# A change to a kernel

A Trainium2 kernel in raw Bass. Each change is traced through the code before it is run; then its result is given, and at the end why.

## The inputs

From the reference program:

~~~python
D_MODEL = 2048
BATCH = 1
SEQ = 512
DEPTH = 1
HEAD_DIM = 128
GDN_HEADS = 8
GDN_WIDTH = GDN_HEADS * HEAD_DIM
GDN_CONV = 4
GDN_CHUNK = 64
MOBA_HEADS = 8
MOBA_WIDTH = MOBA_HEADS * HEAD_DIM
MOBA_BLOCK = 256
MOBA_TOPK = 3
MOBA_QCHUNK = 32
ROPE_THETA = 10000.0
EPS = 1e-6
N_BRANCH = 2
SPLIT_SIZES = [3 * GDN_WIDTH, GDN_WIDTH, GDN_HEADS, GDN_HEADS,
               3 * MOBA_WIDTH, MOBA_WIDTH, N_BRANCH * D_MODEL]
SPLIT_POINTS = [int(s) for s in np.cumsum(SPLIT_SIZES)[:-1]]
IN_COLS = int(sum(SPLIT_SIZES))
kernel_name = "hybrid_gdn_moba_gated_merge"
_drawn_inputs = setup_inputs
def setup_inputs(seed: int = 0) -> dict:
    key = jax.random.key(seed)
    ks = jax.random.split(key, 14)
    f32 = jnp.float32
    x = jax.random.normal(ks[0], (BATCH, SEQ, D_MODEL), f32)
    norm_w = 1.0 + 0.02 * jax.random.normal(ks[1], (DEPTH, D_MODEL), f32)
    w_in = jax.random.normal(ks[2], (DEPTH, D_MODEL, IN_COLS), f32) * D_MODEL ** -0.5
    gdn_conv_w = jax.random.normal(ks[3], (DEPTH, GDN_CONV, 3 * GDN_WIDTH), f32) * GDN_CONV ** -0.5
    gdn_a_log = jnp.log(jax.random.uniform(ks[4], (DEPTH, GDN_HEADS), f32, 1.0, 16.0))
    dt = jnp.exp(jax.random.uniform(ks[5], (DEPTH, GDN_HEADS), f32, np.log(1e-3), np.log(1e-1)))
    gdn_dt_bias = dt + jnp.log(-jnp.expm1(-dt))
    gdn_norm_w = 1.0 + 0.02 * jax.random.normal(ks[6], (DEPTH, HEAD_DIM), f32)
    moba_q_norm_w = 1.0 + 0.02 * jax.random.normal(ks[7], (DEPTH, HEAD_DIM), f32)
    moba_k_norm_w = 1.0 + 0.02 * jax.random.normal(ks[8], (DEPTH, HEAD_DIM), f32)
    w_out_gdn = jax.random.normal(ks[9], (DEPTH, GDN_WIDTH, D_MODEL), f32) * GDN_WIDTH ** -0.5
    w_out_moba = jax.random.normal(ks[10], (DEPTH, MOBA_WIDTH, D_MODEL), f32) * MOBA_WIDTH ** -0.5
    w_o = jax.random.normal(ks[11], (DEPTH, D_MODEL, D_MODEL), f32) * D_MODEL ** -0.5
    return {"x": x, "norm_w": norm_w, "w_in": w_in, "gdn_conv_w": gdn_conv_w,
            "gdn_a_log": gdn_a_log, "gdn_dt_bias": gdn_dt_bias, "gdn_norm_w": gdn_norm_w,
            "moba_q_norm_w": moba_q_norm_w, "moba_k_norm_w": moba_k_norm_w,
            "w_out_gdn": w_out_gdn, "w_out_moba": w_out_moba, "w_o": w_o}
def setup_inputs(seed=0):
    import zlib
    import numpy as np
    out = dict(_drawn_inputs(seed))
    spreads = {}
    factors = {'norm_w': 5.157, 'gdn_norm_w': 8.0, 'moba_q_norm_w': 8.0, 'moba_k_norm_w': 8.0}
    for name, (base, spread) in spreads.items():
        noise = np.random.default_rng([zlib.crc32(name.encode()), seed]).standard_normal(out[name].shape)
        drawn = base * np.exp(spread * noise) if base else spread * noise
        out[name] = __import__('jax').numpy.asarray(drawn.astype(out[name].dtype))
    for name, factor in factors.items():
        out[name] = (out[name] * factor).astype(out[name].dtype)
    return out
~~~

## The kernel

This version passes the check below. Parts that the changes do not touch are left out, as marked.

~~~python
from contextlib import ExitStack
import numpy as np
import concourse.bass as bass
from concourse import mybir
F32 = mybir.dt.float32
F32R = mybir.dt.float32r
ALU = mybir.AluOpType
ACT = mybir.ActivationFunctionType
AX_X = mybir.AxisListType.X
P = 128
D = 2048
T = 512
NT = T // P
KT = D // P
H = 8
# ... lines 16 to 33 left out
COLS = 512
UK = 2
UNIT = UK * COLS
RINGS = 4
SLOT_A, SLOT_B, SLOT_C = range(3)
NP = 7
P11, P12, PS1, PS2, PS4, PS3, P22 = range(NP)
SOURCE = (SLOT_A, SLOT_C, SLOT_B, SLOT_B, SLOT_C, SLOT_A, SLOT_C)
PAIR = (0, 1, 2, 0, 2, 0, 1)
FRESH = (True, True, True, False, False, False, True)
G_QUADS, Y_QUADS, W_QUADS = 4, 4, 2
Y0, YB, W0 = G_QUADS, G_QUADS + 2, G_QUADS + Y_QUADS
NQ = W0 + W_QUADS
BLOCK_E, BLOCK_ROW, BLOCK_COL = (0, 2, 1, 0), (0, 0, 1, 1), (0, 1, 1, 0)
BLOCK_PRODUCT = (P12, PS4, PS3, P22)
LEAD = RINGS
def ku(q):
    return 2 if Y0 <= q < W0 else 4
def unit(q, p=0, j=0):
    return sum(NP * ku(i) for i in range(q)) + p * ku(q) + j
def ended(q, p):
    return unit(q, p, ku(q) - 1) + 1
def formed(q, i, j):
    return sum(4 * ku(b) for b in range(q)) + i * ku(q) + j + 1
def op_loads(q, j, slot, nth):
    quads = sum(j < ku(b) for b in range(q))
    before = (1, N1 // RING, 1)[slot]
    return 16 * (before + (2, 1, 3)[slot] * quads + nth + 1)
def place(n):
    for q in range(NQ):
        if n < unit(q + 1):
            p, j = divmod(n - unit(q), ku(q))
# ... lines 66 to 71 stand in the diff
           (OF_MERGED, PS1): 20, (OF_MERGED, PS3): 21, (OF_MERGED, PS2): 22, (OF_MERGED, PS4): 23}
PART_FREE = ((ended(3, P11), ended(3, P11), ended(3, P12), ended(3, P12), ended(3, PS3), ended(3, PS3), ended(3, P22)),
             (ended(3, PS1), ended(3, PS1), ended(3, PS2), ended(3, PS2), ended(3, P22), ended(5, PS1), ended(5, PS4)))
HI_AT = {unit(3, PS3, 0): (OF_A, P11), unit(3, PS3, 1): (OF_A, P12), unit(3, PS3, 2): (OF_A, PS1),
         unit(3, P22, 0): (OF_A, PS2), unit(4, P11, 0): (OF_A, PS4), unit(4, P11, 1): (OF_A, PS3),
         unit(4, P12, 1): (OF_A, P22),
         unit(4, PS4, 0): (OF_B, P11), unit(4, PS4, 1): (OF_B, P12), unit(4, PS3, 0): (OF_B, PS1),
         unit(4, PS3, 1): (OF_B, PS2), unit(4, P22, 0): (OF_B, PS4), unit(5, PS3, 0): (OF_B, PS3),
         unit(5, P22, 1): (OF_B, P22)}
(C_ID, C_TRIU, C_DMASK, C_CMASK, C_STRICT, C_M16, C_L32, C_L64) = range(8)
NCONST = 8
(HC_G, HC_CG, HC_B, HC_NB, HC_NBE, HC_KD, HC_GL) = range(7)
NHC = 7
RING = 4
R_CONV, R_GW, R_QW, R_KW = 0, 96, 97, 98
SEMS = """
 ident_loaded consts rope_loaded nw_loaded rows_loaded rows_T rows_ready
 x_loaded0 x_loaded1 x_loaded2 x_loaded3 x_rstd x_scaled_a x_scaled_b
 x_T x_hi x_lo w16_loaded w16_hi w16_lo ba_mm ba_copied ba_step hc_set sets
 raw_loaded0 raw_loaded1 raw_loaded2 raw_loaded3
 hi_ready lo_ready win_done win_evac
 hcol cgrow_mm cg_arg cg_eg cg_dt cg_dts
 conv clampd sig silu sqd sq_hi sq_lo ss_mm rn_ln rn norm
 kT_mm kdec kk_mm kkd qk_mm qkd qdec UT_mm Ln LT_mm Ud Ld X1 L32m L64m
 n1_mm L2 U2 n2_mm X2 L4 U4 n3_mm X4 L8 n4_mm X8 ma_mm Y XT mb_mm X
 vT_mm vb ks_mm vbk vn_mm vn st_mm st o_mm o_sq o_hi o_lo o_ss o_ln o_rn o_1 o_2 o_out
 zclamp zsig zs
 b_sq b_hi b_lo b_ss b_ln b_rn b_n b_cos b_sinlo b_sinhi b_rope bvT_mm bvT
# ... lines 100 to 106 stand in the diff
    xs = x[0]
    outs = out[0]
    w_in3 = w_in[0].rearrange("(k p) c -> p k c", p=P)
    wg3 = w_out_gdn[0].rearrange("(k p) c -> p k c", p=P)
    wm3 = w_out_moba[0].rearrange("(k p) c -> p k c", p=P)
    wo3 = w_o[0].rearrange("(k p) c -> p k c", p=P)
    o_dram = nc.dram_tensor("branch_outputs", (2 * H, P, T), F32, kind="Internal").ap()
    g_dram = nc.dram_tensor("gates", (G_QUADS, 4, P, 2 * COLS), F32, kind="Internal").ap()
    own_dram = nc.dram_tensor("row_sums", (4, P, 8, HALF), F32, kind="Internal").ap()
    m_dram = nc.dram_tensor("branch_a", (2, 4, P, 2 * COLS), F32, kind="Internal").ap()
    ctx = ExitStack()
    with ctx:
        def sb(name, shape, dt=F32, at=ctx):
            return at.enter_context(nc.sbuf_tensor(name, shape, dt))
        s = {n: ctx.enter_context(nc.semaphore(n)) for n in SEMS}
        bank = [ctx.enter_context(nc.psum_tensor(f"bank{i}", [P, 512], F32)) for i in range(8)]
        PJ = bank[0:2]
        G0, G1, G2 = bank[2:5]
        A0, A1, A2 = bank[5:8]
        def sb_both(name, shape, at):
            rounded = ExitStack()
            r = sb(name + "_r", shape, F32R, at=rounded)
            rounded.close()
            return sb(name, shape, at=at), r
        h_hi32, h_hi = sb_both("h_hi", [P, KT, T], ctx)
        h_lo32, h_lo = sb_both("h_lo", [P, KT, T], ctx)
        late = ExitStack()
# ... lines 134 to 138 left out
        E = [sb(f"e_block{i}", [P, 2, COLS], at=late) for i in range(3)]
# ... lines 140 to 246 left out
        def merged_hi_plane(p):
            return {P11: region(h_hi, 0, 0), P12: region(h_hi, 1, 0), PS1: S[:, 0, 0], PS2: S[:, 1, 0], PS4: S[:, 1, 1],
                    PS3: region(h_hi, 0, 1), P22: region(h_hi, 1, 1)}[p]
        def merged_lo_plane(p):
            return {P11: S[:, 2, 0], P12: S[:, 2, 1], PS1: S[:, 0, 1], PS2: region(h_lo, 0, 0), PS4: region(h_lo, 1, 0),
                    PS3: region(h_lo, 0, 1), P22: region(h_lo, 1, 1)}[p]
        def merged_f32(p):
            return {P11: region(h_lo32, 0, 0), P12: region(h_lo32, 1, 0), PS1: region(h_hi32, 1, 1),
                    PS2: region(h_lo32, 0, 0), PS4: region(h_lo32, 1, 0), PS3: region(h_lo32, 0, 1),
                    P22: region(h_lo32, 1, 1)}[p]
        def left(q, p, k, t):
# ... lines 258 to 263 left out
            if p in (PS1, PS2, PS4):
                i = (PS1, PS2, PS4).index(p)
                return sums(i, 0)[:, k, tok], sums(i, 1)[:, k, tok]
            kh, th = {P11: (0, 0), P12: (1, 0), PS3: (0, 1), P22: (1, 1)}[p]
# ... lines 268 to 284 left out
        def flat(e):
            return e[:].rearrange("p t c -> p (t c)")
# ... lines 287 to 289 left out
        e_stored = (s["e_stored0"], s["e_stored1"], s["e_stored2"])
        gate_loaded = (s["gate_loaded0"], s["gate_loaded1"])
        x_res = (s["x_res0"], s["x_res1"], s["x_res2"])
        def stored(q, i):
            return 16 * ((2 * q + 1, q + 1, q + 1, 2 * q + 2)[i])
        block = ctx.enter_context(nc.Block())
        @block.sync
        def _(sp):
# ... lines 298 to 325 left out
            sp.dma_start(alog, gdn_a_log.broadcast_to([P, H])).then_inc(s["rows_loaded"], 16)
            sp.dma_start(dtb, gdn_dt_bias.broadcast_to([P, H])).then_inc(s["rows_loaded"], 16)
            load(1, 1, w_in3[:, :, STRIPES[1][1]:STRIPES[1][1] + P])
            sp.dma_start(cst[:], consts[:, C_ID + 1:, :]).then_inc(s["consts"], 16)
            for w in range(2, RING):
                load(w, w, w_in3[:, :, STRIPES[w][1]:STRIPES[w][1] + P])
            sp.wait_ge(s["x_T"], 4 * NT)
            sp.dma_start(cossin[:], rope).then_inc(s["rope_loaded"], 16)
            for w in range(RING, NW):
                slot_free(w)
                load(w, w % RING, w_in3[:, :, STRIPES[w][1]:STRIPES[w][1] + P])
            with sp.Fori(1, H) as i:
                head_loads(i)
            def load_op(q, slot, nth, kb, cb, j):
                sp.dma_start(ops[:, slot, j, :].rearrange("p (k c) -> p k c", k=UK), right(q, kb, cb, j))\
                    .then_inc(op_loaded[slot][j], 16)
            def load_first(q):
                for j in range(ku(q)):
                    if q == 0:
                        sp.wait_ge(s["win_done"], N1 - 3 + j // 2)
                    else:
                        sp.wait_ge(s["op_lo"], unit(q - 1, PS3, min(j, ku(q - 1) - 1)) + 1)
                    load_op(q, SLOT_A, 0, 0, 0, j)
            def load_second(q):
                for j in range(ku(q)):
                    if q == 0:
                        sp.wait_ge(s["win_done"], N1 - 1 + j // 2)
# ... lines 353 to 359 stand in the diff
                    if q == 0:
                        sp.wait_ge(s["win_done"], N1 - 1 + j // 2)
# ... lines 362 to 368 stand in the diff
                    sp.wait_ge(s["t_formed"], formed(q, 0, j))
                    sp.wait_ge(s["op_lo"], unit(q, P11, j) + 1)
                    load_op(q, SLOT_A, 1, 0, 1, j)
            def load_again_c(q, nth):
                for j in range(ku(q)):
                    if nth == 1:
                        sp.wait_ge(s["op_lo"], unit(q, P12, j) + 1)
                    else:
                        sp.wait_ge(s["op_lo"], unit(q, PS4, j) + 1)
                        sp.wait_ge(s["t_formed"], formed(q, 2, j))
                    load_op(q, SLOT_C, nth, 1, 2 - nth, j)
            def load_gate(q, i):
                b = 4 * (q - Y0) + i
                if b < 2:
                    sp.wait_ge(s["t_formed"], formed(Y0 - 1, 3, 3))
                    sp.wait_ge(s["op_lo"], unit(Y0 - 1, P22, 3) + 1)
                else:
# ... lines 386 to 394 stand in the diff
                e = BLOCK_E[i]
                if i == 3:
                    sp.wait_ge(e_stored[e], stored(q - 2, 0))
                elif q == W0:
                    sp.wait_ge(s["yT_mm"], 4 + (4, 3, 2)[e])
                else:
                    sp.wait_ge(e_stored[e], stored(q - 3, (3, 2, 1)[e]))
                sp.dma_start(E[e][:], token_block(xs, q, i)).then_inc(x_res[e], 16)
            def quad_loads(q):
                if q >= W0:
                    load_x(q, 0)
                load_again_a(q)
                load_again_c(q, 1)
                if Y0 <= q < W0:
                    load_gate(q, 0)
                    load_gate(q, 1)
                if q == Y0 - 1:
                    sp.wait_ge(s["pe_unit"], ended(q, PS1))
                    sp.wait_ge(s["o_out"], 16 * H)
                    sp.dma_start(stage(0), o_dram[0:H].rearrange("k p t -> p k t")).then_inc(s["stage_a"], 16)
                if q >= W0:
                    load_x(q, 2)
                    load_x(q, 1)
                    load_x(q, 3)
                load_again_c(q, 2)
                if Y0 <= q < W0:
                    load_gate(q, 2)
# ... lines 422 to 425 left out
                if q == Y0 - 1:
                    sp.wait_ge(s["pe_unit"], ended(q, PS4))
                    sp.wait_ge(s["ob_out"], 16 * H)
                    sp.dma_start(stage(1), o_dram[H:].rearrange("k p t -> p k t")).then_inc(s["stage_b"], 16)
# ... lines 430 to 435 left out
            def load_own(i, dst, sem):
                sp.wait_ge(s["own_stored"], 16 * 4)
# ... lines 438 to 441 left out
            load_own(0, sums32(0), s["stage_a"])
# ... lines 443 to 445 left out
            load_own(1, sums32(1), s["stage_b"])
# ... lines 447 to 452 left out
        def _(pool):
# ... lines 454 to 479 left out
                pool.tensor_tensor(q4(lm[2]), q4(Ln), over(plane(C_L64)), ALU.mult).then_inc(s["L64m"], 1)
                if h is last:
                    store_own(1)
                    store_own(2)
                    store_own(3)
                pool.wait_ge(s["rope_loaded"], 16)
                for c, r in ((0, kr), (1, qr)):
                    pool.wait_ge(s["b_n"], 2 * h + c + 1)
                    pool.wait_ge(s["s_mm"], 4 * h)
                    pool.tensor_tensor(r[:], pt[:, c, :], cos, ALU.mult).then_inc(s["b_cos"], 1)
                pool.wait_ge(s["o_2"], h + 1)
                pool.dma_start(o_dram[bass.ds(h, 1)].rearrange("o p t -> p (o t)"), o1[:]).then_inc(s["o_out"], 16)
            last = H - 1
            def store_own(i):
                pool.wait_ge(s["a_step"], (3, 5, 7, 10)[i])
                pool.dma_start(own_dram[i], own).then_inc(s["own_stored"], 16)
            head(0, None)
            with pool.Fori(1, H - 1) as i:
                head(i, i - 1)
            head(last, last - 1)
            pool.wait_ge(s["ob"], H)
            pool.dma_start(o_dram[2 * H - 1], pr1[:]).then_inc(s["ob_out"], 16)
            def store_block(q, i):
                e = BLOCK_E[i]
                if q < Y0:
                    pool.wait_ge(s["g_sig"], 3 * (4 * q + i) + 3)
                    pool.dma_start(g_dram[q, i], flat(E[e])).then_inc(e_stored[e], 16)
# ... lines 507 to 513 stand in the diff
                for i in range(4):
                    store_block(q, i)
            for e in range(3):
                pool.wait_ge(e_stored[e], stored(NQ - 3, (3, 2, 1)[e]))
        @block.tensor
        def _(pe):
            def products(slot, k0, k1):
                for k in range(k0, k1):
                    c = slice(k * P, (k + 1) * P)
                    pe.matmul(PJ[slot % 2][:], w_hi[slot % 2][:, c], h_hi[:, k, :], start=(k == 0), stop=False,
                              skip_group_check=True)
                    pe.matmul(PJ[slot % 2][:], w_hi[slot % 2][:, c], h_lo[:, k, :], start=False, stop=False,
                              skip_group_check=True)
                    mm = pe.matmul(PJ[slot % 2][:], w_lo[slot][:, c], h_hi[:, k, :], start=False, stop=(k == KT - 1),
                                   skip_group_check=True)
                if k1 == KT:
                    mm.then_inc(s["win_done"], 1)
            def products_half(slot, half):
                tok = slice(half * T // 2, (half + 1) * T // 2)
                for k in range(KT):
                    c = slice(k * P, (k + 1) * P)
                    pe.matmul(PJ[slot % 2][:, tok], w_hi[slot % 2][:, c], h_hi[:, k, tok], start=(k == 0), stop=False)
                    pe.matmul(PJ[slot % 2][:, tok], w_hi[slot % 2][:, c], h_lo[:, k, tok], start=False, stop=False)
                    mm = pe.matmul(PJ[slot % 2][:, tok], w_lo[slot][:, c], h_hi[:, k, tok], start=False,
                                   stop=(k == KT - 1))
                return mm
            def window(n, slot, k0, k1):
                if k0 == 0:
# ... lines 542 to 845 left out
            def product_waits(q, p):
                if p == P11:
# ... lines 848 to 852 left out
                elif p == P12:
# ... lines 854 to 863 left out
                elif p == PS2:
# ... lines 865 to 870 left out
                    pe.wait_ge(s["c_add"], 2 * 4 * q + 2)
            def left_waits(q, p):
                if q == 0 and p in (PS1, PS2, PS4, PS3):
                    pe.wait_ge(s["a_lo"], p - 1)
                elif q in (Y0, YB, W0):
                    pe.wait_ge(s["a_lo"], 4 + NP * (Y0, YB, W0).index(q) + p + 1)
            def product_unit(q, p, j):
                n = unit(q, p, j)
                if j == 0:
                    product_waits(q, p)
                    left_waits(q, p)
                pe.wait_ge(s["op_lo"], n + 1)
                kn = UK * ku(q)
                for t in range(2):
                    if n == 0 and t == 1:
                        pe.wait_ge(s["win_evac"], N1)
                    ps = bank[2 * PAIR[p] + t]
                    for kk in range(UK):
                        k = UK * j + kk
                        c = slice(kk * COLS, (kk + 1) * COLS)
                        a_hi, a_lo = left(q, p, k, t)
                        pe.matmul(ps[:], a_hi, ring_hi[:, n % RINGS, c], start=(FRESH[p] and k == 0), stop=False,
                                  skip_group_check=True)
                        pe.matmul(ps[:], a_hi, ring_lo[:, n % RINGS, c], start=False, stop=False,
                                  skip_group_check=True)
                        mm = pe.matmul(ps[:], a_lo, ring_hi[:, n % RINGS, c], start=False, stop=(k == kn - 1),
                                       skip_group_check=True)
# ... lines 898 to 904 stand in the diff
                    for d in range(4):
                        mm = pe.transpose(bank[6 + d // 2][:, (d % 2) * HALF + t * P:(d % 2) * HALF + (t + 1) * P],
                                          e[:, t * COLS + d * P:t * COLS + (d + 1) * P], ident[:])
                mm.then_inc(s["yT_mm"], 1)
            def attention_tail(n):
                if n == 0:
                    scores(last, 0)
                elif n == 1:
                    scores(last, 1)
                elif n == 2:
                    pTs(last, 0)
                    scores(last, 2)
                elif n == 3:
                    pTs(last, 1)
                    scores(last, 3)
                elif n == 4:
                    pTs(last, 2)
                elif n == 5:
                    pTs(last, 3)
                elif n == 6:
                    pv(last)
            for n in range(N_UNITS):
                q, p, j = place(n)
                product_unit(q, p, j)
# ... lines 929 to 935 stand in the diff
            loaded = (s["raw_loaded0"], s["raw_loaded1"], s["raw_loaded2"], s["raw_loaded3"])
            act.preload_act_table_set("natural_log_exp_and_others")
            def split(n, slot, at):
                if not (isinstance(n, int) and n < 2):
                    act.wait_ge(s["win_done"], n - 1)
                act.wait_ge(loaded[slot], 16 * at)
                act.activation(w_hi[slot % 2][:], raw[slot][:], ACT.Copy).then_inc(s["hi_ready"], 1)
            def split_at(n):
                split(n, n % RING, n // RING + 1)
            def sigmoid(ap, sem, n):
                act.activation(ap, ap, ACT.Exp, scale=-1.0).then_inc(sem, 1)
                act.wait_ge(sem, n + 1)
                act.activation(ap, ap, ACT.Ln, bias=1.0).then_inc(sem, 1)
                act.wait_ge(sem, n + 2)
                act.activation(ap, ap, ACT.Exp, scale=-1.0).then_inc(sem, 1)
            def evac(h, w):
                name = STRIPES[w][0]
                act.wait_ge(s["win_done"], h * NW + w + 1)
                if not (isinstance(h, int) and h == 0):
                    if name in ("gk", "gq"):
                        act.wait_ge(s["norm"], 2 * h + w - 1)
                    elif name == "gv":
                        act.wait_ge(s["silu"], 3 * h)
                    elif name == "gz":
                        act.wait_ge(s["o_2"], h)
                    elif name == "bk":
                        act.wait_ge(s["pv_mm"], h)
# ... lines 963 to 1177 left out
            def op_hi(n):
                q, p, j = place(n)
                if n < LEAD:
                    act.wait_ge(s["ma_mm"], 3 * H)
                else:
                    act.wait_ge(s["pe_unit"], n - LEAD + 1)
                if p in (P11, P12, PS4):
                    act.wait_ge(op_loaded[SOURCE[p]][j], op_loads(q, j, SOURCE[p], (P11, P12, PS4).index(p) // 2))
                else:
                    act.wait_ge(s["t_formed"], formed(q, (PS1, PS2, PS3, P22).index(p), j))
                act.activation(ring_hi[:, n % RINGS, :], ops[:, SOURCE[p], j, :], ACT.Copy).then_inc(s["op_hi"], 1)
            head(last, last - 1)
            def copy_out(q, p):
                e = {P11: 0, PS1: 1, PS2: 2, PS3: 0}[p]
                act.wait_ge(s["pe_unit"], ended(q, p))
                if p == PS3:
                    if q < YB:
                        act.wait_ge(e_stored[0], stored(q, 0))
                    else:
                        act.wait_ge(s["yT_mm"], 4 * (q - YB) + 1)
                elif q > 0:
                    i = (3, 2, 1)[e]
                    if q - 1 < YB:
                        act.wait_ge(e_stored[e], stored(q - 1, i))
                    else:
                        act.wait_ge(s["yT_mm"], 4 * (q - 1 - YB) + i + 1)
                for t in range(2):
                    act.activation(E[e][:, t, :], bank[2 * PAIR[p] + t][:], ACT.Copy).then_inc(s["e_copy"], 1)
            def gate_sigmoid(q, i):
                b = 4 * q + i
                act.wait_ge(s["g_clamp"], b + 1)
                sigmoid(flat(E[BLOCK_E[i]]), s["g_sig"], 3 * b)
            def merged_copy(q, i):
                b = 4 * (q - YB) + i
                act.wait_ge(s["yT_mm"], b + 1)
                k = 8 * (q - YB) + 4 * BLOCK_COL[i]
# ... lines 1214 to 1218 left out
            def own_hi(p):
                src, dst = {PS1: (sums32(0), sums(0, 0)), PS2: (sums32(1), sums(1, 0)), PS4: (sums32(2), sums(2, 0)),
                            PS3: (region(h_lo32, 0, 1), region(h_hi, 0, 1))}[p]
                act.wait_ge({PS1: s["stage_a"], PS2: s["stage_b"], PS4: x_res[1], PS3: x_res[2]}[p], 16)
                if p == PS1:
                    act.wait_ge(s["o_ss"], H)
                elif p == PS2:
# ... lines 1226 to 1230 left out
                act.activation(dst, src, ACT.Copy).then_inc(s["a_hi"], 1)
            def merged_hi(p):
                if p in (P11, P12, P22):
                    act.wait_ge(s["mg_copy"], {P11: 4, P12: 12, P22: 16}[p])
                else:
                    act.wait_ge(s["a_step"], STEP_AT[OF_MERGED, p])
                if p == P22:
                    act.wait_ge(s["a_lo"], 4 + 2 * NP + 3)
                act.wait_ge(s["pe_unit"], {P11: ended(YB - 1, P11), P12: ended(W0 - 1, PS3), PS1: ended(W0 - 1, P11),
                                           PS2: ended(W0 - 1, PS1), PS4: ended(W0 - 1, PS2), PS3: ended(W0 - 1, P22),
                                           P22: ended(W0 - 1, PS4)}[p])
                act.activation(merged_hi_plane(p), merged_f32(p), ACT.Copy).then_inc(s["a_hi"], 1)
            def branch_hi(phase, p):
                b = phase - OF_A
                if p in (P11, P12, P22):
                    act.wait_ge(s["stage_a" if b == 0 else "stage_b"], 32)
                    if b == 1:
                        act.wait_ge(s["a_lo"], 4 + NP)
                    src = stage_part(b, *{P11: (0, 0), P12: (1, 0), P22: (1, 1)}[p])
                else:
                    act.wait_ge(s["a_step"], STEP_AT[phase, p])
                    src = branch_part(b, p, 1, True)
                act.wait_ge(s["pe_unit"], PART_FREE[b][p])
                act.activation(branch_part(b, p, 0), src, ACT.Copy).then_inc(s["a_hi"], 1)
            op_hi(0)
            op_hi(1)
            evac(last, 7)
            op_hi(2)
            zsig(last, 1)
            op_hi(3)
            softmax(last, 0)
            op_hi(4)
            softmax(last, 1)
            pTc(last, 0)
            op_hi(5)
            softmax(last, 2)
            pTc(last, 1)
            op_hi(6)
            softmax(last, 3)
            pTc(last, 2)
            op_hi(7)
# ... lines 1272 to 1278 stand in the diff
                op_hi(n)
                for q in range(W0):
                    for p in (P11, PS1, PS2, PS3):
                        if n == ended(q, p) + LEAD - 1:
                            copy_out(q, p)
# ... lines 1284 to 1290 stand in the diff
                if n == unit(0, PS2, 1):
                    own_hi(PS4)
                if n == unit(0, PS2, 3):
                    own_hi(PS3)
                if n in HI_AT:
                    branch_hi(*HI_AT[n])
                if n in merged_hi_at:
                    merged_hi(merged_hi_at[n])
        @block.vector
        def _(dve):
            def split(n, slot):
                dve.wait_ge(s["hi_ready"], n + 1)
                dve.tensor_tensor(w_lo[slot][:], raw[slot][:], w_hi[slot % 2][:].bitcast(F32), ALU.subtract)\
                    .then_inc(s["lo_ready"], 1)
            def columns(h):
                dve.tensor_copy(hcol[:].rearrange("p k t -> p (k t)"),
                                hc[:, bass.ds(h, 1), :, :].rearrange("p h k t -> p (h k t)")).then_inc(s["hcol"], 1)
            def cgrow(h):
                dve.wait_ge(s["cgrow_mm"], h + 1)
                dve.wait_ge(s["cg_dts"], h)
                for t in range(NT):
                    dve.scalar_tensor_tensor(dT[:, tile4(t)], G2[:, tile4(t)], hcol[:, HC_CG, t:t + 1],
                                             plane(C_DMASK), ALU.subtract, ALU.add).then_inc(s["cg_arg"], 1)
            def conv(h, c):
                name, col = (("gk", H), ("gq", 0), ("gv", 2 * H))[c]
                r, y = rawc[name], cv[name]
                dve.wait_ge(s["win_evac"], h * NW + c + 1)
                dve.wait_ge((s["ks_mm"], s["qk_mm"], s["vT_mm"])[c], (3 * h, h, h)[c])
# ... lines 1319 to 1322 left out
                for j in range(3):
                    dve.wait_ge(s["conv"], n + j + 1)
                    dve.scalar_tensor_tensor(y[:], r[:, 1 + j:1 + j + T], tap(j), y[:], ALU.mult, ALU.add)\
# ... lines 1326 to 1353 left out
            def LT(h):
# ... lines 1355 to 1360 left out
                dve.tensor_tensor(q4(xa), q4(Ud), over(ident[:]), ALU.add).then_inc(s["X1"], 1)
# ... lines 1362 to 1371 left out
            def n2(h):
# ... lines 1373 to 1375 left out
                dve.tensor_tensor(xb[:], G2[:], xa[:], ALU.add).then_inc(s["X2"], 1)
            def n3(h):
                dve.wait_ge(s["n3_mm"], h + 1)
                dve.wait_ge(s["X2"], h + 1)
                dve.tensor_tensor(xa[:], G2[:], xb[:], ALU.add).then_inc(s["X4"], 1)
            def n4(h):
                dve.wait_ge(s["n4_mm"], h + 1)
                dve.wait_ge(s["X4"], h + 1)
                dve.tensor_tensor(xb[:], G2[:], xa[:], ALU.add).then_inc(s["X8"], 1)
# ... lines 1385 to 1393 left out
            def mb(h, k):
# ... lines 1395 to 1401 left out
                dve.tensor_tensor(b[:], g, a[:], ALU.add).then_inc(s["X"], 1)
            def kS(h, t):
                dve.wait_ge(s["ks_mm"], 3 * h + t)
                dve.wait_ge(s["vb"], h + 1)
                dve.scalar_tensor_tensor(vb[:, tile4(t)], G1[:, :P], hcol[:, HC_NBE, t:t + 1], vb[:, tile4(t)],
                                         ALU.mult, ALU.add).then_inc(s["vbk"], 1)
            def state(h, t):
# ... lines 1409 to 1411 left out
                else:
                    dve.wait_ge(s["st"], 3 * h + t)
                    dve.scalar_tensor_tensor(st[t % 2][:], st[(t - 1) % 2][:], hcol[:, HC_GL, t:t + 1], G2[:, :P],
                                             ALU.mult, ALU.add).then_inc(s["st"], 1)
# ... lines 1416 to 1436 left out
            def b_norm(h, c):
# ... lines 1438 to 1452 left out
                dve.tensor_tensor(r[:], r[:], pt[:, 3, :], ALU.add).then_inc(s["b_rope"], 1)
# ... lines 1454 to 1457 left out
            def softmax_max(h, t):
                ps = (A0, A1)[t % 2]
                dve.wait_ge(s["s_mm"], 4 * h + t + 1)
                dve.tensor_tensor(ps[:, tile4(t)], ps[:, tile4(t)], plane(C_CMASK), ALU.add)\
# ... lines 1462 to 1602 left out
            def decays():
                dve.wait_ge(s["ba_mm"], 2)
                dve.wait_ge(s["rows_loaded"], 96)
                parts = A0[:, :NT * 4 * H].rearrange("p (t b c) -> p t b c", t=NT, b=2)
                dve.tensor_copy(ab, parts[:, :, 0, :]).then_inc(s["hc_set"], 1)
                dve.wait_ge(s["hc_set"], 1)
                dve.tensor_tensor(ab, ab, parts[:, :, 1, :], ALU.add).then_inc(s["hc_set"], 1)
                dve.wait_ge(s["hc_set"], 2)
                dve.tensor_scalar(ba[:, 0], ab[:, :, 0:H], LEAST, None, ALU.max).then_inc(s["ba_step"], 1)
                dve.tensor_tensor(ba[:, 1], ab[:, :, H:2 * H], dtb.unsqueeze(1).broadcast_to([P, NT, H]), ALU.add)\
                    .then_inc(s["ba_step"], 1)
                dve.wait_ge(s["ba_step"], 9)
                dve.scalar_tensor_tensor(ba[:, 3], ba[:, 1], 0.0, ba[:, 2], ALU.max, ALU.add)\
# ... lines 1616 to 1641 left out
            def a_step(n, dst, a, b, op):
                dve.wait_ge(s["a_step"], n - 1)
                dve.tensor_tensor(dst, a, b, op).then_inc(s["a_step"], 1)
            def own_step(n):
                if n == 1:
                    dve.tensor_tensor(own, a21h, a22h, ALU.add).then_inc(s["a_step"], 1)
                elif n == 2:
                    a_step(2, own, own, a21l, ALU.add)
                elif n == 3:
                    a_step(3, own, own, a22l, ALU.add)
                elif n == 4:
                    dve.wait_ge(s["own_stored"], 16)
                    a_step(4, own, own, a11h, ALU.subtract)
                elif n == 5:
                    a_step(5, own, own, a11l, ALU.subtract)
                elif n == 6:
                    dve.wait_ge(s["own_stored"], 32)
                    a_step(6, own, a12h, own, ALU.subtract)
                elif n == 7:
                    a_step(7, own, own, a12l, ALU.add)
                elif n == 8:
                    dve.wait_ge(s["own_stored"], 48)
                    a_step(8, own, a21h, a11h, ALU.subtract)
                elif n == 9:
                    a_step(9, own, own, a21l, ALU.add)
                else:
                    a_step(10, own, own, a11l, ALU.subtract)
# ... lines 1669 to 1671 left out
            def op_lo(n):
                q, p, j = place(n)
                dve.wait_ge(s["op_hi"], n + 1)
                if n < 2:
                    dve.wait_ge(s["mb_mm"], 3 * H)
                elif n < RINGS:
                    dve.wait_ge(s["o_mm"], 4 * H)
                dve.tensor_tensor(ring_lo[:, n % RINGS, :], ops[:, SOURCE[p], j, :],
                                  ring_hi[:, n % RINGS, :].bitcast(F32), ALU.subtract).then_inc(s["op_lo"], 1)
            head(last, last - 1)
            def residual(q, p):
                e, nth = {P11: (0, 1), PS1: (1, 1), PS2: (2, 1), PS3: (0, 2)}[p]
                dve.wait_ge(s["pe_unit"], ended(q, p))
                dve.wait_ge(x_res[e], 16 * ((2, 1, 1)[e] * (q - W0) + nth + (0, 1, 1)[e]))
                for t in range(2):
                    dve.tensor_tensor(E[e][:, t, :], bank[2 * PAIR[p] + t][:], E[e][:, t, :], ALU.add)\
                        .then_inc(s["e_copy"], 1)
            def block_add(q, i):
                e, p = BLOCK_E[i], BLOCK_PRODUCT[i]
                dve.wait_ge(s["pe_unit"], ended(q, p))
                dve.wait_ge(s["e_copy"], 8 * q + (2, 6, 8, 8)[i])
                for t in range(2):
                    dve.tensor_tensor(E[e][:, t, :], bank[2 * PAIR[p] + t][:], E[e][:, t, :], ALU.add)\
                        .then_inc(s["c_add"], 1)
                if q < W0:
                    dve.wait_ge(s["c_add"], 2 * (4 * q + i) + 2)
                if q < Y0:
# ... lines 1699 to 1707 stand in the diff
                dve.wait_ge(s["a_hi"], n)
                dve.tensor_tensor(dst, src, hi.bitcast(F32), ALU.subtract).then_inc(s["a_lo"], 1)
            def own_lo(p):
                hi, lo, src = {PS1: (sums(0, 0), sums(0, 1), sums32(0)), PS2: (sums(1, 0), sums(1, 1), sums32(1)),
                               PS4: (sums(2, 0), sums(2, 1), sums32(2)),
                               PS3: (region(h_hi, 0, 1), region(h_lo, 0, 1), region(h_lo32, 0, 1))}[p]
                lo_part(p - 1, lo, src, hi)
            def branch_step(phase, p):
                b = phase - OF_A
                dst, n = branch_part(b, p, 1, True), STEP_AT[phase, p]
                dve.wait_ge(s["stage_a" if b == 0 else "stage_b"], 32)
                dve.wait_ge(s["pe_unit"], PART_FREE[b][p])
                st11, st12 = stage_part(b, 0, 0), stage_part(b, 1, 0)
                st21, st22 = stage_part(b, 0, 1), stage_part(b, 1, 1)
                if p == PS1:
                    a_step(n, dst, st21, st22, ALU.add)
                elif p == PS2:
                    a_step(n, dst, branch_part(b, PS1, 1, True), st11, ALU.subtract)
                elif p == PS4:
                    a_step(n, dst, st12, branch_part(b, PS2, 1, True), ALU.subtract)
                else:
                    a_step(n, dst, st21, st11, ALU.subtract)
            def branch_lo(phase, p):
                b = phase - OF_A
                if p in (P11, P12, P22):
                    src = stage_part(b, *{P11: (0, 0), P12: (1, 0), P22: (1, 1)}[p])
                else:
                    src = branch_part(b, p, 1, True)
                lo_part(4 + NP * b + p + 1, branch_part(b, p, 1), src, branch_part(b, p, 0))
            def merged_step(n):
                a11, a12, s1 = merged_f32(P11), merged_f32(P12), merged_f32(PS1)
                a21, a22 = region(h_lo32, 0, 1), merged_f32(P22)
                if n == 19:
                    dve.wait_ge(s["mg_copy"], 14)
                    dve.wait_ge(s["pe_unit"], ended(W0 - 1, PS4))
                    a_step(19, s1[:, 4:8], a21[:, 4:8], a22[:, 4:8], ALU.add)
                elif n == 20:
                    dve.wait_ge(s["mg_copy"], 16)
                    a_step(20, s1[:, 0:4], a21[:, 0:4], a22[:, 0:4], ALU.add)
                elif n == 21:
                    a_step(21, a21, a21, a11, ALU.subtract)
                elif n == 22:
                    dve.wait_ge(s["a_hi"], 4 + 2 * NP + 1)
                    a_step(22, a11, a21, a22, ALU.add)
                else:
                    dve.wait_ge(s["a_hi"], 4 + 2 * NP + 2)
                    a_step(23, a12, a12, a11, ALU.subtract)
            def merged_lo(p):
                if p == PS1:
                    dve.wait_ge(s["pe_unit"], ended(W0 - 1, P12))
# ... lines 1758 to 1778 left out
            def forms(q, p, j):
                if p == (P12 if q == W0 else P11) and q > 0:
# ... lines 1781 to 1784 left out
                elif late and (p, j) == (PS2, 0):
# ... lines 1786 to 1788 left out
                if p == PS2:
# ... lines 1790 to 1819 left out
            branch_steps_at = {unit(3, PS3, 0): (OF_A, PS1), unit(3, PS3, 1): (OF_A, PS2),
                               unit(3, P22, 3): (OF_A, PS4), unit(4, P11, 0): (OF_A, PS3),
                               unit(4, PS2, 0): (OF_B, PS1), unit(4, PS2, 1): (OF_B, PS2),
                               unit(4, PS4, 0): (OF_B, PS4), unit(5, PS4, 1): (OF_B, PS3)}
            branch_lo_at = {unit(3, PS3, 2): (OF_A, P11), unit(3, PS3, 3): (OF_A, P12), unit(3, P22, 0): (OF_A, PS1),
                            unit(4, P11, 1): (OF_A, PS2), unit(4, P12, 0): (OF_A, PS4), unit(4, P12, 1): (OF_A, PS3),
                            unit(4, PS1, 0): (OF_A, P22),
                            unit(4, PS4, 1): (OF_B, P11), unit(4, PS3, 0): (OF_B, P12), unit(4, PS3, 1): (OF_B, PS1),
                            unit(4, P22, 0): (OF_B, PS2), unit(4, P22, 1): (OF_B, PS4), unit(5, PS3, 1): (OF_B, PS3),
                            unit(5, P22, 1): (OF_B, P22)}
            for n in range(8, N_UNITS):
                q, p, j = place(n)
                op_lo(n)
                for qb in range(NQ):
                    for pb in range(NP):
                        if n == ended(qb, pb) + LEAD - 1:
                            if qb >= W0 and pb in (P11, PS1, PS2, PS3):
                                residual(qb, pb)
                            if pb in BLOCK_PRODUCT:
                                block_add(qb, BLOCK_PRODUCT.index(pb))
                forms(q, p, j)
                if q == 0:
                    if (p, j) == (PS1, 2):
                        own_lo(PS2)
                    elif (p, j) == (PS2, 2):
                        own_lo(PS4)
                    elif (p, j) == (PS4, 0):
                        own_lo(PS3)
                if n in branch_steps_at:
# ... lines 1849 to 1855 stand in the diff
                elif n == unit(W0, P12, 1):
                    merged_step(19)
                elif n == unit(W0, P12, 2):
                    merged_step(20)
                elif n == unit(W0, P12, 3):
                    merged_lo(PS1)
                elif n == unit(W0, PS1, 0):
                    merged_step(21)
                elif n == unit(W0, PS1, 1):
                    merged_step(22)
                elif n == unit(W0, PS1, 2):
                    merged_step(23)
                elif n == unit(W0, PS1, 3):
                    merged_lo(PS2)
                elif n == unit(W0, PS2, 2):
                    merged_lo(PS4)
                elif n == unit(W0, PS4, 0):
                    merged_lo(PS3)
                elif n == unit(W0, PS4, 2):
                    merged_lo(P22)
            block_add(NQ - 1, 3)
_INS = ["x", "norm_w", "w_in", "gdn_conv_w", "gdn_a_log", "gdn_dt_bias", "gdn_norm_w", "moba_q_norm_w",
        "moba_k_norm_w", "w_out_gdn", "w_out_moba", "w_o"]
def shape_constants():
    r, c = np.arange(P)[:, None], np.arange(P)[None, :]
    cst = np.zeros((P, NCONST, P), np.float32)
    cst[:, C_ID] = r == c
    cst[:, C_TRIU] = r <= c
# ... lines 1884 to 1910 left out
~~~

## The check

Each version is built for the chip and then run in the instruction-level simulator with its race detector on. The run must end, and the outputs must be finite and agree with the reference within bounds. A version can fail by a data race, a semaphore race, a deadlock, NaN or inf, wrong values, a read of memory that it has not written, or a refusal by the build. The simulator fills memory that was never written with NaN and refuses most reads of bytes that still belong to an earlier tile. The race detector takes semaphore waits and drains, with what follows from them, as order. Queue order serves between TensorE's matmuls and transposes, except in the row-tile case below; on another engine it does not order a compute instruction's write after an earlier compute instruction's read, whatever the distance. It also counts as data races, when nothing orders them, two engines on one PSUM bank and 32-partition quadrant, reads included; two matmuls from different row tiles of one tiling mode into one bank and quadrant; and two Pool instructions in which different Q7 cores both read or both write the same 16 partitions, the cores being counted from each operand's start partition. A wait on an engine's compute instruction covers its earlier compute instructions. Most reads of SBUF or PSUM bytes last written under another tensor's name are refused, padding included.

## Change 1, to the kernel above

~~~diff
--- before.py
+++ after.py
@@ -66,6 +66,9 @@
             return q, p, j
     return NQ, 0, n - unit(NQ)
 N_UNITS = unit(NQ)
+BY_DMA = 2
+def turn_late(q, i):
+    return 2 if 4 * (q - YB) + i < BY_DMA else 0
 OWN, OF_A, OF_B, OF_MERGED = range(4)
 STEP_AT = {(OF_A, PS1): 11, (OF_A, PS2): 12, (OF_A, PS4): 13, (OF_A, PS3): 14,
            (OF_B, PS1): 15, (OF_B, PS2): 16, (OF_B, PS4): 17, (OF_B, PS3): 18,
@@ -100,7 +103,7 @@
  s_mm s_mask s_max s_nmax s_exp s_rec s_norm pT_mm pT pv_mm ob ob_out
  t_formed op_hi op_lo pe_unit e_copy c_add g_clamp g_sig y_g y_sum yT_mm mg_copy
  gate_loaded0 gate_loaded1 x_res0 x_res1 x_res2
- e_stored0 e_stored1 e_stored2 stage_a stage_b a_step own_stored a_hi a_lo
+ e_stored0 e_stored1 e_stored2 stage_a stage_b a_step own_stored part_added a_hi a_lo
 """.split()
 def hybrid_layer(nc, x, norm_w, w_in, gdn_conv_w, gdn_a_log, gdn_dt_bias, gdn_norm_w, moba_q_norm_w,
                  moba_k_norm_w, w_out_gdn, w_out_moba, w_o, consts, rope, out):
@@ -353,7 +356,7 @@
                     else:
                         sp.wait_ge(s["t_formed"], formed(q - 1, 3, min(j, ku(q - 1) - 1)))
                         if j >= ku(q - 1):
-                            sp.wait_ge(s["y_sum"], 2 * 4)
+                            sp.wait_ge(s["y_sum"], 2 * 4 - BY_DMA)
                     load_op(q, SLOT_B, 0, 0, 1, j)
             def load_third(q):
                 for j in range(ku(q)):
@@ -362,7 +365,7 @@
                     else:
                         sp.wait_ge(s["op_lo"], unit(q - 1, P22, min(j, ku(q - 1) - 1)) + 1)
                         if j >= ku(q - 1):
-                            sp.wait_ge(s["y_sum"], 2 * 4 - 1)
+                            sp.wait_ge(s["y_sum"], 2 * 4 - BY_DMA - 1)
                     load_op(q, SLOT_C, 0, 1, 0, j)
             def load_again_a(q):
                 for j in range(ku(q)):
@@ -386,9 +389,9 @@
                     sp.wait_ge(s["y_g"], b - 1)
                 sp.wait_ge(e_stored[BLOCK_E[i]], stored(q - Y0, i))
                 sp.dma_start(gate_tile(b), g_dram[q - Y0, i]).then_inc(gate_loaded[b % 2], 16)
-                if q >= YB:
-                    if b - 4 * 2 >= 2:
-                        sp.wait_ge(s["y_sum"], b - 4 * 2 - 1)
+                if q >= YB and b - 8 >= BY_DMA:
+                    if b - 8 >= BY_DMA + 2:
+                        sp.wait_ge(s["y_sum"], b - 8 - BY_DMA - 1)
                     sp.wait_ge(e_stored[BLOCK_E[i]], stored(q - 2, i))
                     sp.dma_start(part_tile(b), m_dram[q - YB, i]).then_inc(gate_loaded[b % 2], 16)
             def load_x(q, i):
@@ -507,7 +510,15 @@
                 elif q < YB:
                     pool.wait_ge(s["y_g"], 4 * (q - Y0) + i + 1)
                     pool.dma_start(m_dram[q - Y0, i], flat(E[e])).then_inc(e_stored[e], 16)
-                elif q >= W0:
+                elif q < W0:
+                    b = 4 * (q - YB) + i
+                    if b < BY_DMA:
+                        pool.wait_ge(s["y_g"], 8 + b + 1)
+                        pool.wait_ge(e_stored[e], stored(q - 2, i))
+                        if b > 0:
+                            pool.wait_ge(s["part_added"], 16 * b)
+                        pool.dma_start(flat(E[e]), m_dram[q - YB, i], accum_op=ALU.add).then_inc(s["part_added"], 16)
+                else:
                     pool.wait_ge(s["c_add"], 2 * (4 * q + i) + 2)
                     pool.dma_start(token_block(outs, q, i), E[e][:]).then_inc(e_stored[e], 16)
             for q in range(NQ):
@@ -898,7 +909,10 @@
                 mm.then_inc(s["pe_unit"], 1)
             def merged_turn(q, i):
                 b = 4 * (q - YB) + i
-                pe.wait_ge(s["y_sum"], b + 1)
+                if b < BY_DMA:
+                    pe.wait_ge(s["part_added"], 16 * (b + 1))
+                else:
+                    pe.wait_ge(s["y_sum"], b + 1 - BY_DMA)
                 pe.wait_ge(s["mg_copy"], 2 * b)
                 e = flat(E[BLOCK_E[i]])
                 for t in range(2):
@@ -929,7 +943,7 @@
                 attention_tail(n)
                 for i in range(4):
                     for qb in (YB, YB + 1):
-                        if n == ended(qb, BLOCK_PRODUCT[i]) + 2:
+                        if n == ended(qb, BLOCK_PRODUCT[i]) + 2 + turn_late(qb, i):
                             merged_turn(qb, i)
         @block.scalar
         def _(act):
@@ -1272,7 +1286,7 @@
             own_hi(PS1)
             pTc(last, 3)
             copy_out(0, P11)
-            merged_hi_at = {unit(W0 - 1, P12, 1): P11, unit(W0, P11, 3): P12, unit(W0, P12, 2): PS1,
+            merged_hi_at = {unit(W0 - 1, PS1, 1): P11, unit(W0, P11, 3): P12, unit(W0, P12, 2): PS1,
                             unit(W0, PS1, 2): PS2, unit(W0, PS2, 1): PS4, unit(W0, PS2, 3): PS3,
                             unit(W0, PS4, 1): P22}
             for n in range(8, N_UNITS):
@@ -1284,7 +1298,7 @@
                     for i in range(4):
                         if q < Y0 and n == ended(q, BLOCK_PRODUCT[i]) + LEAD + 1:
                             gate_sigmoid(q, i)
-                        if q >= YB and n == ended(q, BLOCK_PRODUCT[i]) + LEAD + 2:
+                        if q >= YB and n == ended(q, BLOCK_PRODUCT[i]) + LEAD + 2 + turn_late(q, i):
                             merged_copy(q, i)
                 if n == unit(0, PS1, 1):
                     own_hi(PS2)
@@ -1699,9 +1713,10 @@
                     dve.tensor_scalar(flat(E[e]), flat(E[e]), LEAST, None, ALU.max).then_inc(s["g_clamp"], 1)
                 elif q < W0:
                     b = 4 * (q - Y0) + i
-                    dve.wait_ge(gate_loaded[b % 2], 16 * (b // 2 + 1 + max(0, b // 2 - 3)))
+                    parts = (b - 8 - BY_DMA) // 2 + 1 if b - 8 >= BY_DMA else 0
+                    dve.wait_ge(gate_loaded[b % 2], 16 * (b // 2 + 1 + parts))
                     dve.tensor_tensor(flat(E[e]), flat(E[e]), gate_tile(b), ALU.mult).then_inc(s["y_g"], 1)
-                    if q >= YB:
+                    if b - 8 >= BY_DMA:
                         dve.wait_ge(s["y_g"], b + 1)
                         dve.tensor_tensor(flat(E[e]), flat(E[e]), part_tile(b), ALU.add).then_inc(s["y_sum"], 1)
             def lo_part(n, dst, src, hi):
@@ -1849,7 +1864,7 @@
                     branch_step(*branch_steps_at[n])
                 if n in branch_lo_at:
                     branch_lo(*branch_lo_at[n])
-                if n == unit(W0 - 1, PS1, 0):
+                if n == unit(W0 - 1, PS2, 0):
                     merged_lo(P11)
                 elif n == unit(W0, P11, 3):
                     merged_lo(P12)
~~~

### Trace

1. Hunks in order.
 - `BY_DMA = 2` and `turn_late` added: index helpers.
 - New semaphore `part_added`.
 - `load_second`, `load_third`: `y_sum` thresholds 8→6 and 7→5, guarding ops slots B and C, j≥2.
 - `load_gate`: part loads only for blocks with b-8≥2; reuse wait shifted by 2.
 - `store_block`: for q 6..7 and b<2, Pool issues an accumulating DMA `m_dram`→`E[e]`.
 - `merged_turn`: PE waits `part_added` for b<2, else `y_sum` less 2.
 - PE call site and ACT `merged_copy` site: +2 units for b<2.
 - `merged_hi_at`: P11 moved to `unit(W0-1, PS1, 1)`.
 - `block_add`: the `gate_loaded` count changes, and the DVE part add is skipped for b<2.
 - `merged_lo(P11)` moved to `unit(W0-1, PS2, 0)`.

2. Numbers. Y0=4, YB=6, W0=8, NQ=10. `ku` is 4 for q 0..3 and 8..9, else 2. unit(4)=112, unit(6)=140, unit(7)=154, unit(8)=168. Ends for q=6: P11 142, P12 144, PS1 146, PS2 148, PS4 150, PS3 152, P22 154. For q=7: P11 156, P12 158. The DMA blocks are (6,0) on E[0] and (6,1) on E[2].

3. `y_sum` recount. DVE increments it for b=10..15, six times. `load_second` waits 8-2=6, the sum of b=15; `load_third` waits 5, the sum of b=14. Both are the events that 8 and 7 named before. The PE wait `b + 1 - BY_DMA` gives 1 for merged block 2 and 6 for block 7. The counts match. Can a wait be unreachable? No, the maximum is 6.

4. `load_gate` reuse. At b=10 and 11 the part tile has its first use and no `y_sum` wait; at b=12 the wait is 12-8-2-1=1, the sum of b=10, same parity. At b=15 it is 4, the sum of b=13. The first fill now comes later than the old one at b=8, behind `y_g` ≥ b-1 = 9. The address of `part_tile` is left out, but no earlier fill is introduced.

5. `gate_loaded` counts. b=8: 16*5, gates 0,2,4,6,8. b=10: `parts` = 1, 16*7: six gates and one part. b=11: 7 likewise. b=15: 8+3=11: eight gates and parts 11, 13, 15. Could another load fill the count for b=8? Gate 10 on this semaphore is issued only after `y_g` ≥ 9, which DVE raises after the b=8 wait. The same holds for b=9 and gate 11 (`y_g` ≥ 10). Closed.

6. The accumulating DMA. It is issued from Pool, which the Trainium skill's DMA page requires for accumulate; both sides are F32, [128, 1024], no cast. That page warns that nothing holds the destination between its read and its write.
 - Before it: E[0] holds `copy_out(6, P11)` + P12 + gate multiply. Pool waits `y_g` ≥ 9 for block 0 and 10 for block 1, exactly those multiplies.
 - The source `m_dram[0, i]` was stored in q=4. `stored(4, 0)`=16*9, and E[0] stores are two a quad, so (4,0) is the ninth; `stored(4, 1)`=16*5 is the fifth of E[2].
 - Can a later store fill that count? `copy_out(4, PS3)` waits `e_stored[0]` ≥ stored(4,0) before rewriting E[0], and store (4,3) follows that write through `y_g`. E[2] likewise waits `e_stored[e], stored(q - 1, i)`. Stores per buffer are serial.

7. After it: PE `merged_turn` waits `part_added` 16 or 32. The second DMA is issued only after `pool.wait_ge(s["part_added"], 16 * b)` with b=1, so 16 can come only from the first DMA. The next writer of E[0] is `copy_out(6, PS3)`, waiting `yT_mm` ≥ 1; of E[2], `copy_out(7, PS2)`, waiting `yT_mm` ≥ 2. Each follows a PE turn that waited on the DMA. DVE does not touch E[0] again until `block_add(6, 3)`, after `e_copy`. No unordered pair appears.

8. Turn schedule on PE. Turn(6,0): 144+4=148. Turn(6,1): 150+4=154. Turn(6,2): 152+2=154. Turn(6,3): 156. Two turns fall at n=154; the `for i` loop gives block 1 first, so `yT_mm` keeps block order.

9. Does the doubled turn at 154 deadlock? Turn(6,2) waits `mg_copy` ≥ 4, raised by ACT's `merged_copy(6, 1)` at n=150+4+4=158. ACT first runs `op_hi(158)`, needing `pe_unit` ≥ 158-4+1=155. `product_unit(154)` is issued before the turns, so `pe_unit` reaches 155. It closes with nothing to spare.
 - ACT `copy_out(6, PS3)` at 155 needs `yT_mm` ≥ 1, already raised at PE n=148.
 - At ACT 158, `merged_copy(6, 1)` then `merged_copy(6, 2)` run in that order; the latter waits `yT_mm` ≥ 3, released by the former.
 - `op_hi(158)` is unit(7,PS1,0) and needs `t_formed`, from `forms`, whose body is left out; it is reached for q=7 by DVE from n=154. DVE's printed waits there are `block_add(6, 2)` at 155 (`pe_unit` 152, `e_copy` 56) and `block_add(6, 3)` at 157 (`pe_unit` 154). All are met with PE stopped at 155.

10. Producers of the DMA's release. `block_add(6, 0)` runs at DVE n=147 and PE waits at 148: `op_lo(147)` needs `op_hi(147)`, needing `pe_unit` 144. `block_add(6, 1)` at DVE 153 needs `pe_unit` 150 and `e_copy` 54, given by `copy_out(6, PS2)` at ACT 151. Pool's preceding waits are q=5 stores (`y_g` ≤ 8). SP's gates b=8 and 9 need `y_g` ≥ 7 and 8. No cycle.

11. ACT 152 `merged_copy(6, 0)`: `op_hi(152)` needs `pe_unit` 149, reached before the turn at 148. Turn(6,1) then finds `mg_copy` 2. Turn(6,3) needs `y_sum` 2 (DVE 157) and `mg_copy` 6 (ACT 158). `copy_out(7, P11)` at ACT 159 needs `yT_mm` 4, from that turn at PE 156. PE 156 needs `op_lo(156)`, earlier than all of these. Turn(7,0) at 160 needs `mg_copy` 8 from ACT 160, whose `op_hi(160)` needs `pe_unit` 157.

12. Moved `merged_hi(P11)`: the old place, 157, would now wait for `mg_copy` 4 ahead of ACT's own copy at 158. The new place is 154+4+1=159, after it. It reads blocks (6,0) and (6,1), k 0..7 of the first token half; 4 counts both.

13. Moved `merged_lo(P11)`: DVE n=160, waiting for the nineteenth `a_hi` from ACT 159. ACT 159 needs DVE no further than `y_sum` 2 at 157, the forms being made earlier. PE needs `a_lo` 19 only at unit 168. The later overwriter of its source, `a_step(22, ...)`, waits `a_step` 21 first, which covers DVE's earlier reads.

14. Banks 6 and 7: `PAIR` tops at 2, so products use banks 0..5; turns alternate with copies by `mg_copy` ≥ 2b. Memory is unchanged apart from one semaphore.

15. Weighing. The riskiest new access is the accumulate into E[0] and E[2]; it is closed by Pool's `y_g` and `e_stored` waits before and PE's `part_added` wait after. The tightest schedule point is PE 154 against ACT 158, closed by `product_unit` preceding the turns. No fault stands; the forecast is a pass, with residual doubt in the omitted `forms` body and tile addresses.

Verdict before the run: it passes the check (chance of passing: 85 in 100).

### Result

The version passed the check. It also gave the right result on a Trainium2 chip.

## Why change 1 passed

A near version deadlocked:

~~~text
DeadlockException: Deadlock detected!
simulate(): machine quiescent with 43 timeline(s) still parked — deadlock:
  core 0 I-4596: parked on SemWait { wait: SyncWait { sync_type: semaphore, id: 239, ant_name: Some("mg_copy"), wait_mode: sem_ge_imm, wait_value: Some(6), wait_reg: None }, receive_overhead_ns: 29 }
  core 0 I-4614: parked on DeviceAc
~~~

From that version to this one:

~~~diff
--- before.py
+++ after.py
@@ -67,5 +67,5 @@
     return NQ, 0, n - unit(NQ)
 N_UNITS = unit(NQ)
-BY_DMA = 5
+BY_DMA = 2
 def turn_late(q, i):
     return 2 if 4 * (q - YB) + i < BY_DMA else 0
~~~

The place most easily broken is the order of two ACT waits around turn (6,3). `copy_out(7, P11)` runs at ACT unit 156+3=159 and waits `yT_mm` ≥ 4, which turn (6,3) raises. That turn first waits `pe.wait_ge(s["mg_copy"], 2 * b)` with b=3, so 6, raised by `merged_copy(6, 2)`.

`return 2 if 4 * (q - YB) + i < BY_DMA else 0` keeps this right. With `BY_DMA = 2`, block 2 is not late: `merged_copy(6, 2)` runs at ACT 152+6=158, one unit before the wait on `yT_mm`, and turn (6,3) runs at PE 156.

With `BY_DMA = 5`, blocks 2 and 3 are late. `merged_copy(6, 2)` moves to ACT 160 and turn (6,3) to PE 158. ACT stops at 159 on the turn, and the turn needs the copy queued behind that wait. The message names `mg_copy` with `wait_value: Some(6)`, which is that turn. The message is cut off before ACT's wait, but by the printed call sites ACT cannot reach that copy at 160 without first passing the wait at 159.

The rule comes from the code, with the Trainium skill's PSUM page stating that ScalarE's queue is strict FIFO. The data side holds through `y_g` and `e_stored` before the accumulating DMA and `part_added` after it.

The trace in hindsight. The forecast was right. Step 11 decided it: it sets `mg_copy` 6 at ACT 158 before "`copy_out(7, P11)` at ACT 159 needs `yT_mm` 4", the pair that the near version reverses. Steps 8 and 9 supply its unit numbers, and their recount agrees.

Step 9 is incomplete where it says "DVE's printed waits there are `block_add(6, 2)` at 155 (`pe_unit` 152, `e_copy` 56)": b=10 also waits `gate_loaded[0]` at 16*7=112. SP can supply it, since its `y_g` ≥ 9 is met by then.

Step 9 rested on the left-out body of `forms`, steps 9 and 11 to 13 on the left-out lines of `merged_copy` and `merged_lo`, and step 4 on an unseen tile address. The passing run settles these for the simulator.

To carry over. When a change delays some turns between two in-order engines, recompute for each engine the order of the delayed release against its fixed later waits, at the block count chosen. Here a copy must precede the wait on the next block's turn.
